# A change to a kernel

A Trainium2 kernel in raw Bass for eight cores. Each change is traced through the code before it is run; then its result is given, and at the end why.

## The inputs

From the reference program:

~~~python
D_MODEL = 2048
BATCH = 4
SEQ = 4096
DEPTH = 1
CHUNK = 64
Q_BLOCK = 128
EPS = 1e-6
NEG_INF = -1e30
ROPE_THETA = 10000.0
MLA_HEADS = 8
Q_LORA = 512
KV_LORA = 256
QK_NOPE = 128
QK_ROPE = 64
V_HEAD = 128
MLA_WIDTH = MLA_HEADS * V_HEAD
FOX_HEADS = 8
FOX_HEAD_DIM = 128
FOX_WIDTH = FOX_HEADS * FOX_HEAD_DIM
MIX_WIDTH = MLA_WIDTH + FOX_WIDTH
IN_SPLITS = (Q_LORA, KV_LORA, QK_ROPE, FOX_WIDTH, FOX_WIDTH, FOX_WIDTH, FOX_HEADS)
IN_DIM = sum(IN_SPLITS)
FFN_HIDDEN = ((8 * D_MODEL // 3 + 255) // 256) * 256
kernel_name = "hybrid_mla_fox_parallel_heads"
def setup_inputs(seed: int = 0) -> dict:
    key = jax.random.key(seed)
    ks = jax.random.split(key, 20)
    def nrm(k, shape, fan_in):
        return jax.random.normal(k, shape, jnp.float32) * fan_in ** -0.5
    def gain(k, shape):
        return 1.0 + 0.02 * jax.random.normal(k, shape, jnp.float32)
    x = jax.random.normal(ks[0], (BATCH, SEQ, D_MODEL), jnp.float32)
    offset = jax.random.randint(ks[1], (BATCH,), 0, 4096, dtype=jnp.int32)
    positions = (jnp.arange(SEQ, dtype=jnp.int32)[None, :] + offset[:, None]).astype(jnp.int32)
    return {
        "x": x,
        "positions": positions,
        "g_attn_norm": gain(ks[2], (DEPTH, D_MODEL)),
        "w_in": nrm(ks[3], (DEPTH, D_MODEL, IN_DIM), D_MODEL),
        "b_forget": jax.random.uniform(ks[4], (DEPTH, FOX_HEADS), jnp.float32, 1.0, 4.0),
        "g_q_lat": gain(ks[5], (DEPTH, Q_LORA)),
        "w_uq": nrm(ks[6], (DEPTH, Q_LORA, MLA_HEADS * (QK_NOPE + QK_ROPE)), Q_LORA),
        "g_kv_lat": gain(ks[7], (DEPTH, KV_LORA)),
        "w_ukv": nrm(ks[8], (DEPTH, KV_LORA, MLA_HEADS * (QK_NOPE + V_HEAD)), KV_LORA),
        "g_out_mla": gain(ks[9], (DEPTH, MLA_WIDTH)),
        "g_out_fox": gain(ks[10], (DEPTH, FOX_WIDTH)),
        "w_out": nrm(ks[11], (DEPTH, MIX_WIDTH, D_MODEL), MIX_WIDTH),
        "g_ffn_norm": gain(ks[12], (DEPTH, D_MODEL)),
        "w_gate": nrm(ks[13], (DEPTH, D_MODEL, FFN_HIDDEN), D_MODEL),
        "w_up": nrm(ks[14], (DEPTH, D_MODEL, FFN_HIDDEN), D_MODEL),
        "w_down": nrm(ks[15], (DEPTH, FFN_HIDDEN, D_MODEL), FFN_HIDDEN),
        "g_final_norm": gain(ks[16], (D_MODEL,)),
    }
~~~

## The kernel

This version passes the check below. Parts that the changes do not touch are left out, as marked.

~~~python
import contextlib
import math
import numpy as np
import concourse.bass as bass
import concourse.mybir as mybir
from concourse.bass_utils import run_bass_kernel_spmd
F32 = mybir.dt.float32
BF16 = mybir.dt.bfloat16
I32 = mybir.dt.int32
U8 = mybir.dt.uint8
AF = mybir.ActivationFunctionType
ALU = mybir.AluOpType
AX = mybir.AxisListType
D = 2048
S = 4096
NB = 32
NO = 16
NT = 8
FF = 5632
NCH = FF // 128
EPS = 1e-6
QSCALE = 1.0 / math.sqrt(192.0)
FSCALE = 1.0 / math.sqrt(128.0)
PI = float(np.pi)
NEG = -1.0e30
MAGIC = 12582912.0
C1 = 6.28125
C2 = 2 * PI - 6.28125
ARENA_BYTES = 212224
# ... lines 30 to 32 left out
    def __init__(self, sem):
        self.sem = sem
        self.n = 0
        self.total = 0
        self.value = {}
        Signal.every.append(self)
    def up(self, *keys, by=1):
        self.n += by
        if Signal.counting:
            self.total = self.n
            for key in keys:
                self.value[key] = self.n
        return self.sem, by
    def landed(self, *keys):
        return self.up(*keys, by=16)
    def at(self, key):
        if Signal.counting:
            return self.sem, 0
        return self.sem, self.value[key]
    def now(self):
        return self.sem, self.n
    def last(self):
        return self.sem, self.total
class Stream:
    def __init__(self, eng=None):
        self.e = eng
        self.seen = {}
    def wait_ge(self, sem, v):
        if v > self.seen.get(sem.name, 0):
            self.seen[sem.name] = v
            if self.e is not None:
                self.e.wait_ge(sem, v)
    def then_inc(self, sem, by):
        return self
    def matmul(self, out, lhsT, rhs, start, stop):
        return self if self.e is None else self.e.matmul(out, lhsT=lhsT, rhs=rhs, start=start, stop=stop)
    def transpose(self, out, in_, identity):
        return self if self.e is None else self.e.transpose(out=out, in_=in_, identity=identity)
    def activation(self, **kw):
        return self if self.e is None else self.e.activation(**kw)
    def copy(self, out, in_):
        return self if self.e is None else self.e.copy(out=out, in_=in_)
    def tensor_copy(self, out, in_):
        return self if self.e is None else self.e.tensor_copy(out=out, in_=in_)
    def tensor_tensor(self, out, in0, in1, op):
        return self if self.e is None else self.e.tensor_tensor(out=out, in0=in0, in1=in1, op=op)
    def tensor_scalar(self, out, in0, scalar1, scalar2=None, op0=ALU.mult, **kw):
        return self if self.e is None else self.e.tensor_scalar(out=out, in0=in0, scalar1=scalar1, scalar2=scalar2, op0=op0, **kw)
    def scalar_tensor_tensor(self, out, in0, scalar, in1, op0, op1):
        return self if self.e is None else self.e.scalar_tensor_tensor(out=out, in0=in0, scalar=scalar, in1=in1, op0=op0, op1=op1)
    def tensor_reduce(self, out, in_, op):
        return self if self.e is None else self.e.tensor_reduce(out=out, in_=in_, axis=AX.X, op=op)
    def reciprocal(self, out, in_):
        return self if self.e is None else self.e.reciprocal(out=out, in_=in_)
    def memset(self, ap, v):
        return self if self.e is None else self.e.memset(ap, v)
    def dma_start(self, out, in_):
        return self if self.e is None else self.e.dma_start(out=out, in_=in_)
def blk_n(m, ty):
    return (m // 4) * 8 + ty * 4 + m % 4
def slot_of(t):
    return t if t < 2 else (t - 1) % 2
def before_in_slot(t):
    return {2: 1, 3: 0, 4: 2, 5: 3, 6: 4, 7: 5}.get(t)
# ... lines 97 to 103 left out
    def take(n, us, lag=1.5):
        out = []
        for i in range(n):
            b = min(range(7), key=lambda x: free[x])
            now[0] += us
            free[b] = now[0] + lag
            former.append(lies.get(b))
            lies[b] = len(bank)
            out.append(len(bank))
            bank.append(b)
        return out
    def kslot(key):
        stores.append(key)
        return len(stores) - 1
    def load(t, c):
        plan.append(dict(kind="load", t=t, c=c))
    def vec(t, c):
        plan.append(dict(kind="vec", t=t, c=c))
    def psq(t, c):
        now[0] += 0.9
        plan.append(dict(kind="psq", t=t, c=c))
    def nat(t):
        plan.append(dict(kind="nat", t=t, uses=take(1, 0.3)))
    def prep(t):
        steps = [(load, 0), (load, 1), (vec, 0), (load, 2), (vec, 1), (psq, 0), (load, 3), (vec, 2), (psq, 1), (vec, 3), (psq, 2), (psq, 3)]
        return [lambda f=f, c=c: f(t, c) for f, c in steps] + [lambda: nat(t)]
    held = {}
    def lat(kind, t):
        d = dict(kind=kind, t=t, uses=take(2, 3.5, 1e6) + take(1, 3.5, 2.5) if kind == "kl" else take(4, 3.5, 1e6), lat=lats[0])
        lats[0] += 1
        if kind == "kl":
            d["store"] = kslot(("kpe", t))
        held[kind, t] = d
        plan.append(d)
    def latn(kind, t):
        d = held[kind, t]
        plan.append(dict(kind=kind + "n", t=t, of=d["uses"][0:2] if kind == "kl" else d["uses"], lat=d["lat"], uses=take(1, 0.9)))
    def latf(kind, t):
        d = held[kind, t]
        of = d["uses"][0:2] if kind == "kl" else d["uses"]
        for i, n in enumerate(of):
            free[bank[n]] = now[0] + 2.5 + 0.7 * i
        plan.append(dict(kind=kind + "f", t=t, of=of, lat=d["lat"]))
    def val(t, blk):
        plan.append(dict(kind="V", t=t, blk=blk, uses=take(3, 2.4, 2.5), v=values[0]))
        values[0] += 1
    def key(t, h):
        plan.append(dict(kind="K", t=t, h=h, uses=take(1, 3.5), store=kslot(("K", h, t))))
    def query(t, h):
        plan.append(dict(kind="Q", t=t, h=h, uses=take(1, 3.5), store=kslot(("Q", h, t // 2))))
    def rope(step):
        plan.append(dict(kind="rope", step=step))
    def queries(t):
        u = [lambda: lat("ql", t), lambda: query(t, 0), lambda: latn("ql", t), lambda: query(t, 1), lambda: latf("ql", t)]
        return u + [lambda h=h: query(t, h) for h in range(2, 8)]
    def tile(t):
        u = [lambda: lat("kl", t), lambda: val(t, 0), lambda: latn("kl", t), lambda: val(t, 1), lambda: latf("kl", t)]
        u += [lambda b=b: val(t, b) for b in range(2, 4)]
        u += [lambda h=h: key(t, h) for h in range(8)]
        return u + (queries(t) if t % 2 == 0 else [])
    def weave(main, side):
        n, m, j = len(main), len(side), 0
        for i, f in enumerate(main):
            f()
            while j < m and (j + 1) * n <= (i + 1) * m:
                side[j]()
                j += 1
# ... lines 171 to 198 left out
    early = iter([0, 1, 2, 4, 5, 6, 3])
# ... lines 200 to 207 left out
    plan.append(dict(kind="cb", uses=take(1, 0.3)))
    return plan, stores, bank, former
HORD = list(range(8, 16)) + list(range(8))
def attention_units():
    units = []
    for hi, hh in enumerate(HORD):
# ... lines 214 to 254 left out
def attention_schedule():
# ... lines 256 to 259 left out
    U = len(units)
# ... lines 261 to 293 left out
    def due(step):
        return total * max(0, step - 10) / 560.0
# ... lines 296 to 302 left out
        plan.append(dict(kind="pv", u=u, group=groups[0]))
# ... lines 304 to 310 left out
    def follow(step):
        now = [d for s, d in later if s <= step]
        later[:] = [(s, d) for s, d in later if s > step]
        for d in now:
            if d["kind"] == "tr":
                d["use"] = take(1, d["u"]["hh"] < 8)[0]
            plan.append(d)
# ... lines 318 to 338 left out
    def one():
        b = turn[0] % 8
        turn[0] += 1
        before = held.get(b)
        held[b] = number[0]
        number[0] += 1
        return b, held[b], before
    def put(kind, **kw):
        plan.append(dict(kind=kind, **kw))
    def mix(j, ct, half, last):
        put("mix", j=j, ct=ct, half=half, first=half == 1, last=last, use=one())
    def transposes(j):
        put("tr", j=j, uses=[one(), one()])
# ... lines 352 to 392 left out
def weight_slot(tg, c):
    if tg == 1 and c < 4:
        return 3 + c
    return {NCH - 2: 1, NCH - 1: 2}.get(c, c % 3)
def down_slot(tg, n):
    return (n - 33 + 8) % 11 if tg == 0 and n >= 33 else n % 11
def before_of(slots):
    out, seen = [], {}
    for n, s in enumerate(slots):
        out.append(seen.get(s))
        seen[s] = n
    return out
def build_program():
    nc = bass.Bass("TRN2", target_bir_lowering=False)
    Signal.every = []
    def din(name, shape, dt=F32):
        return nc.dram_tensor(name, list(shape), dt, kind="ExternalInput").ap()
# ... lines 410 to 417 left out
    w_uqn = din("w_uqn", [128, 4, 1024])
    w_uqp = din("w_uqp", [128, 4, 1024])
# ... lines 420 to 428 left out
    g_out = din("g_out", [D])
# ... lines 430 to 439 left out
    out_d = nc.dram_tensor("out", [S // 2, D], F32, kind="ExternalOutput").ap()
    def scratch(name, shape, dt=BF16):
        return nc.dram_tensor(name, list(shape), dt, kind="Internal").ap()
    KTM = scratch("s_ktm", [8, 128, S])
    KTF = scratch("s_ktf", [8, 128, S])
    VM = scratch("s_vm", [8, 128, NB, 128])
    VF = scratch("s_vf", [8, 128, NB, 128])
    QTN = scratch("s_qtn", [8, 128, S // 2])
    QTP = scratch("s_qtp", [8, 64, S // 2])
    QTF = scratch("s_qtf", [8, 128, S // 2])
    OTS = scratch("s_ots", [8, 128, 16, 256])
    X1S = scratch("s_x1", [8, 128, D], F32)
    H2S = scratch("s_h2", [2, 128, 16, 512])
    KPE = scratch("s_kpe", [64, S])
    ROPE = scratch("s_rope", [3, 32, S], F32)
    CB = scratch("s_cb", [128, 3, 128])
    KVN = scratch("s_kvn", [8, 128, 2, 512])
    QNT = scratch("s_qnt", [4, 128, 4, 512])
# ... lines 458 to 461 left out
    IN, STORES, BANK, FORMER = input_schedule()
    ATT, UNITS, STG, LIES, LAY_THERE = attention_schedule()
    MIX = mixer_schedule()
    SLOT_BEFORE = [before_of([weight_slot(tg, c) for c in range(NCH)]) for tg in range(2)]
    DOWN_BEFORE = [before_of([down_slot(tg, n) for n in range(44)]) for tg in range(2)]
    LAST_USE = {}
    IN_READERS = {}
    STORE_OF = {k: j for j, k in enumerate(STORES)}
    STG_OF = {k: j for j, k in enumerate(STG)}
    with contextlib.ExitStack() as es:
        arena = es.enter_context(nc.sbuf_tensor("arena", [128, ARENA_BYTES], U8))[:]
        ps_all = es.enter_context(nc.psum_tensor("bank", [128, 4096], F32))[:]
        banks = [ps_all[:, i * 512:(i + 1) * 512] for i in range(8)]
        def bf_bank(i):
            return banks[i].bitcast(BF16).rearrange("p (a b) -> p a b", a=8)
        size = {F32: 4, BF16: 2, I32: 4, U8: 1}
        def at(off, shape, dt):
            n = 1
            for s in shape:
                n *= s
            assert off % 64 == 0 and off + n * size[dt] <= ARENA_BYTES, (off, shape)
            v = arena[:, off:off + n * size[dt]].bitcast(dt)
            if len(shape) == 2:
                v = v.rearrange("p (a b) -> p a b", a=shape[0])
            elif len(shape) == 3:
                v = v.rearrange("p (a b c) -> p a b c", a=shape[0], b=shape[1])
            return v
        def sig(name):
            return Signal(es.enter_context(nc.semaphore(name)))
        def sigs(name, n):
            return [sig("%s%d" % (name, i)) for i in range(n)]
# ... lines 493 to 519 left out
        wuqn, wuqp = at(11264, [4, 1024], BF16), at(19456, [4, 1024], BF16)
        kvn, qnt = at(27648, [8, 2, 512], BF16), at(44032, [4, 4, 512], BF16)
        KT = at(64512, [2, S], BF16)
        V = at(80896, [2, NB, 130], BF16)
# ... lines 524 to 526 left out
        QP = at(118016, [2, S // 2], BF16)
        gout = at(126208, [D], F32)
        PT = at(134400, [8, 512], BF16)
# ... lines 530 to 546 left out
        cq = (at(172288, [2, 512], F32), at(187648, [2, 512], F32))
# ... lines 548 to 567 left out
        pe_in, pe_at, pe_up, pe_ff = sig("pe_in"), sig("pe_at"), sig("pe_up"), sig("pe_ff")
        ac_in, ac_at, ac_ff = sig("ac_in"), sig("ac_at"), sig("ac_ff")
        dv_in, dv_at, dv_ff = sig("dv_in"), sig("dv_at"), sig("dv_ff")
# ... lines 571 to 574 left out
        l_upw, l_kvn, l_qnt = l_wvf, l_wfk, l_wkl
        l_tri, l_maskM, l_maskF, l_gout, l_kpe, s_cb = sig("l_tri"), sig("l_maskM"), sig("l_maskF"), sig("l_gout"), sig("l_kpe"), sig("s_cb")
        l_KT, l_V = [sigs("l_KT%d_" % i, 4) for i in range(2)], [sigs("l_V%d_" % i, 4) for i in range(2)]
        l_QT, l_cb, l_QP = sigs("l_QT", 2), sigs("l_cb", 2), sigs("l_QP", 2)
        l_cq, s_stg, s_vs2, s_OT = sigs("l_cq", 2), sigs("s_stg", 4), sigs("s_vs2", 4), sigs("s_OT", 2)
# ... lines 580 to 590 left out
        SIDE_READER = {}
# ... lines 592 to 597 left out
        MIX_READER = {}
# ... lines 599 to 606 left out
        FIRST_HALF = {d["t"] * 4 + d["blk"]: d["use"] for d in ATT if d["kind"] == "v" and d["hf"] == 0}
        LAST_LATENT = max(d["use"] for d in ATT if d["kind"] in ("v", "kn", "qn", "qp"))
        LAST_UNIT = {u["hi"]: u["id"] for u in UNITS}
        V_OF = {d["t"] * 4 + d["blk"]: d["v"] for d in IN if d["kind"] == "V"}
        LAT_OF = {(d["kind"], d["t"]): d["lat"] for d in IN if d["kind"] in ("kl", "ql")}
# ... lines 612 to 614 left out
        LAST_IN = [max(n for n in range(len(BANK)) if BANK[n] == b) for b in range(7)]
        LAST_Q = [d["uses"][0] for d in IN if d["kind"] == "Q"][-1]
        END_IN = max(n for d in IN for n in d.get("uses", ()))
        def own_v(ap):
            return ap.rearrange("p (g o i) h -> p g o i h", g=4, o=2)[:, :, 0]
        def oth_v(ap):
            return ap.rearrange("p (g o i) h -> p g o i h", g=4, o=2)[:, :, 1]
        def g4(ap):
            return ap.rearrange("p (g i) h -> p g i h", g=4)
        def pe_program(pe):
            def bank_for(n):
                if FORMER[n] is not None:
                    for reader in IN_READERS[FORMER[n]]:
                        pe.wait_ge(*reader.at(("bank", FORMER[n])))
                return banks[BANK[n]]
            def side_for(n):
                if LAY_THERE[n] is not None:
                    pe.wait_ge(*SIDE_READER[LAY_THERE[n]].at(("free", LAY_THERE[n])))
                return LIES[n]
            pe.wait_ge(*dv_in.at("onesb"))
            for d in IN:
# ... lines 636 to 694 left out
                elif kind == "cb":
                    n = d["uses"][0]
                    b = bank_for(n)
                    pe.wait_ge(*dv_in.at("rel"))
                    pe.transpose(b[:, 0:128], rel.rearrange("p h a -> p (h a)"), identf).then_inc(*pe_in.up(("acc", n)))
            first_unit = True
            for d in ATT:
# ... lines 702 to 749 left out
                elif kind == "tr":
# ... lines 751 to 753 left out
                    for q in range(4):
                        m = pe.transpose(bf_bank(b)[:, q, :], obf[:, gs, q], identb)
                    m.then_inc(*pe_up.up(("side", d["use"]), ("tr", g)))
                elif kind == "v":
                    b, hf, blk = side_for(d["use"]), d["hf"], d["blk"]
                    pe.wait_ge(*l_upw[1].at("up"))
                    pe.wait_ge(*l_kvn[d["t"]].at("l"))
                    for k in range(2):
                        m = pe.matmul(banks[b], kvn[:, d["t"], k, blk * 128:(blk + 1) * 128], wkv[:, k, hf * 512:(hf + 1) * 512], k == 0, k == 1)
                    m.then_inc(*pe_up.up(("side", d["use"])))
                elif kind == "kn":
                    b, h = side_for(d["use"]), d["h"]
                    pe.wait_ge(*l_upw[0].at("up"))
                    pe.wait_ge(*l_kvn[d["t"]].at("l"))
                    for k in range(2):
                        m = pe.matmul(banks[b], wkn[:, k, h * 128:(h + 1) * 128], kvn[:, d["t"], k], k == 0, k == 1)
                    m.then_inc(*pe_up.up(("side", d["use"])))
                elif kind in ("qn", "qp"):
                    b, g = side_for(d["use"]), d["g"]
                    w, o = (wuqn, d["h"] * 128) if kind == "qn" else (wuqp, d["half"] * 512 + d["c"] * 128)
                    pe.wait_ge(*l_upw[2 if kind == "qn" else 3].at("up"))
                    pe.wait_ge(*l_qnt[g].at("l"))
                    for k in range(4):
# ... lines 777 to 783 left out
            def mix_bank(use):
                if use[2] is not None:
                    pe.wait_ge(*MIX_READER[use[2]].at(("bank", use[2])))
                return banks[use[0]]
            for d in MIX:
# ... lines 789 to 801 left out
                elif kind == "tr":
                    j = d["j"]
                    pe.wait_ge(*dv_ff.at(("hn", j)))
                    for half in range(2):
                        mix_bank(d["uses"][half])
                        for kq in range(8):
                            k = half * 8 + kq
                            m = pe.transpose(bf_bank(d["uses"][half][0])[:, kq, :], hn2[:, j % 2, k * 128:(k + 1) * 128], identb)
                        m.then_inc(*pe_ff.up(("tr", j, half)))
                elif kind in ("gate", "up"):
                    tg, c, tt = d["tg"], d["c"], d["tt"]
# ... lines 813 to 844 left out
        def act_program(ac):
            ac.dma_start(gat, g_attn).then_inc(*l_gat.landed("g"))
            ac.dma_start(bfg, b_fg.partition_broadcast(128)).then_inc(*l_cst.landed())
            ac.dma_start(invf, invf_d).then_inc(*l_invf.landed("f"))
            ac.dma_start(dlt, dlt_d.rearrange("p (a n) -> p a n", a=2)).then_inc(*l_cst.landed())
            ac.dma_start(gq, g_q).then_inc(*l_cst.landed())
            ac.dma_start(gkv, g_kv).then_inc(*l_cst.landed("all"))
            for q in range(4):
                ac.dma_start(pos_i[q * 32:(q + 1) * 32, :], pos_d[q * 1024:(q + 1) * 1024].partition_broadcast(32)).then_inc(*l_pos.landed("pos"))
            for d in IN:
                kind, t = d["kind"], d.get("t")
# ... lines 856 to 870 left out
                elif kind == "rope" and d["step"] == 3:
                    for ri, tl in enumerate((cosT, sinT, t1)):
                        if ri == 0:
                            ac.wait_ge(*ac_in.at("cos"))
                        else:
                            ac.wait_ge(*dv_in.at(("rope", ri)))
                        for q in range(4):
                            ac.dma_start(ROPE[ri][:, q * 1024:(q + 1) * 1024], tl[q * 32:(q + 1) * 32, :]).then_inc(*l_rope.landed("rope"))
                elif kind == "psq" and d["c"] == 3:
                    p = before_in_slot(t)
# ... lines 881 to 887 left out
                elif kind in ("kl", "ql"):
                    if d["lat"] > 0:
                        ac.wait_ge(*s_lat.at(d["lat"] - 1))
                    for i, n in enumerate(d["uses"][0:2] if kind == "kl" else d["uses"]):
                        ac.wait_ge(*pe_in.at(("acc", n)))
                        ac.activation(out=lst[:, i], in_=banks[BANK[n]], func=AF.Square).then_inc(*ac_in.up(("zq", d["lat"], i)))
                elif kind in ("kln", "qln"):
# ... lines 895 to 898 left out
                elif kind == "V":
                    v, n = d["v"] % 2, d["uses"]
                    rs = rnat[:, s, d["blk"]:d["blk"] + 1]
                    if d["v"] >= 2:
                        ac.wait_ge(*s_v[v].at(d["v"] - 2))
                    ac.wait_ge(*dv_in.at(("rnat", t)))
                    ac.wait_ge(*pe_in.at(("acc", n[0])))
                    ac.activation(out=vst[:, v, 0:344], in_=banks[BANK[n[0]]][:, 0:344], func=AF.Identity, scale=rs).then_inc(*ac_in.up(("bank", n[0])))
                    ac.wait_ge(*pe_in.at(("acc", n[2])))
                    ac.activation(out=vst[:, v, 688:1024], in_=banks[BANK[n[2]]][:, 0:336], func=AF.Identity, scale=rs).then_inc(*ac_in.up(("bank", n[2])))
                elif kind == "early" and d["part"] != 3:
                    ac.wait_ge(*pe_in.at(("acc", LAST_Q)))
                    tile_loads(ac, d["part"] // 4, d["part"] % 4)
                    if d["part"] == 2:
                        q_load(ac, 0)
                elif kind == "seam":
                    ac.wait_ge(*dv_in.at("z"))
                    ac.activation(out=lpos, in_=z, func=AF.Exp, scale=-1.0).then_inc(*ac_in.up("expz"))
                    ac.wait_ge(*ac_in.at("expz"))
                    ac.wait_ge(*dv_in.at("oneb"))
                    ac.activation(out=lpos, in_=lpos, func=AF.Ln, bias=oneb, scale=1.0).then_inc(*ac_in.up("lpos"))
                elif kind == "chain":
                    ac.wait_ge(*dv_in.at("rel"))
                    ac.activation(out=wrel.rearrange("p a h -> p h a"), in_=rel, func=AF.Exp).then_inc(*ac_in.up("wrel"))
            ac.wait_ge(*pe_in.at(("acc", END_IN)))
            for d in ATT:
                kind = d["kind"]
# ... lines 926 to 950 left out
            for d in MIX:
# ... lines 952 to 961 left out
                elif kind == "tr":
# ... lines 963 to 966 left out
                    for half in range(2):
                        ac.wait_ge(*pe_ff.at(("tr", j, half)))
                        ac.copy(h2T[:, i // 4, half * 8:(half + 1) * 8, i % 4 * 128:(i % 4 + 1) * 128], bf_bank(d["uses"][half][0])).then_inc(*ac_ff.up(("h2T", j), ("bank", d["uses"][half][1])))
                elif kind == "gate":
# ... lines 971 to 991 left out
        def dve_program(dv):
# ... lines 993 to 998 left out
            for d in IN:
                kind, t = d["kind"], d.get("t")
                s = slot_of(t) if t is not None else 0
                if kind == "vec":
                    c, n = d["c"], t * 4 + d["c"]
                    p = before_in_slot(t)
                    if p is not None:
                        dv.wait_ge(*pe_in.at(("acc", LAST_USE[p])))
                    dv.wait_ge(*l_gat.at("g"))
                    dv.wait_ge(*l_x[n % 2].at(n))
# ... lines 1009 to 1041 left out
                elif kind == "nat":
                    n, p = d["uses"][0], before_in_slot(t)
                    if p is not None:
                        dv.wait_ge(*ac_in.at(("bank", [e["uses"][2] for e in IN if e["kind"] == "V" and e["t"] == p][-1])))
                        dv.wait_ge(*dv_in.at(("bank", [e["uses"][2] for e in IN if e["kind"] == "V" and e["t"] == p][-1])))
                    dv.wait_ge(*pe_in.at(("acc", n)))
                    dv.tensor_copy(rnat[:, s], banks[BANK[n]][:, 0:4]).then_inc(*dv_in.up(("bank", n), ("rnat", t)))
                elif kind == "kl":
                    n, j = d["uses"][2], d["store"]
                    dv.wait_ge(*pe_in.at(("acc", n)))
                    dv.wait_ge(*l_cs.at(t))
                    if t > 0:
# ... lines 1054 to 1065 left out
                elif kind in ("kln", "qln"):
# ... lines 1067 to 1070 left out
                    if kind == "kln":
                        dv.wait_ge(*dv_in.at(("kpe", t)))
                    dv.wait_ge(*pe_in.at(("acc", n)))
                    dv.tensor_tensor(fac, banks[BANK[n]], rbc[:, s], ALU.mult).then_inc(*dv_in.up(("bank", n)))
                    dv.wait_ge(*dv_in.now())
# ... lines 1076 to 1084 left out
                elif kind == "V":
# ... lines 1086 to 1089 left out
                    dv.wait_ge(*dv_in.at(("rnat", t)))
                    dv.wait_ge(*pe_in.at(("acc", n[1])))
                    dv.tensor_scalar(vst[:, v, 344:688], banks[BANK[n[1]]][:, 0:344], rs).then_inc(*dv_in.up(("bank", n[1])))
                    dv.wait_ge(*ac_in.at(("bank", n[2])))
                    dv.tensor_scalar(flog[:, t * 4 + d["blk"], :], banks[BANK[n[2]]][:, 336:344], rs).then_inc(*dv_in.up(("bank", n[2])))
                elif kind == "early" and d["part"] == 0:
                    dv.wait_ge(*pe_in.at(("acc", LAST_Q)))
                    for sl in range(2):
                        dv.memset(V[:, sl, :, 128:130], 1.0).then_inc(*dv_in.up("vones"))
                elif kind in ("K", "Q"):
# ... lines 1100 to 1102 left out
                    dv.wait_ge(*ac_in.at(("rbc", t)))
                    dv.wait_ge(*pe_in.at(("acc", n)))
                    if kind == "K":
                        dv.tensor_tensor(kst[:, j % 4], banks[BANK[n]], rbc[:, s], ALU.mult).then_inc(*dv_in.up(("bank", n)))
# ... lines 1107 to 1115 left out
                elif kind == "chain":
                    bt, bo = d["uses"]
                    dv.wait_ge(*pe_in.at(("acc", bo)))
                    dv.tensor_copy(tbc.rearrange("p n h -> p (n h)"), banks[BANK[bo]][:, 0:256]).then_inc(*dv_in.up(("bank", bo)))
                    dv.tensor_copy(negc.rearrange("p n h -> p (n h)"), banks[BANK[bt]][:, 0:256]).then_inc(*dv_in.up(("bank", bt)))
# ... lines 1121 to 1139 left out
                elif kind == "cb":
                    n = d["uses"][0]
                    dv.wait_ge(*pe_in.at(("acc", n)))
                    dv.tensor_copy(relT, banks[BANK[n]][:, 0:128]).then_inc(*dv_in.up(("bank", n)))
                    dv.wait_ge(*pe_in.at(("acc", d["uses"][0])))
                    for k in range(3):
                        dv.wait_ge(*dv_in.now())
# ... lines 1147 to 1150 left out
            for d in ATT:
# ... lines 1152 to 1177 left out
                elif kind == "norm":
# ... lines 1179 to 1188 left out
                    elif part == 1:
                        dv.wait_ge(*l_gout.at("g"))
                        if gr >= 2:
                            dv.wait_ge(*pe_up.at(("tr", gr - 2)))
                        dv.wait_ge(*dv_at.at(("unit", gr)))
                        dv.tensor_tensor(obf[:, gs], of3, gout[:, hh * 128:(hh + 1) * 128].unsqueeze(1).broadcast_to([128, 4, 128]), ALU.mult).then_inc(*dv_at.up(("obf", gr)))
                    elif part == 2:
                        if gr >= 1:
# ... lines 1197 to 1207 left out
                    dv.tensor_copy(OTh[:, u["hi"] % 2, u["g"] * 512:(u["g"] + 1) * 512], bf_bank(LIES[d["use"]])[:, 0:4, :].rearrange("p a b -> p (a b)")).then_inc(*dv_at.up(("side", d["use"]), ("free", d["use"])))
# ... lines 1209 to 1223 left out
                elif kind == "qp":
                    j, half = d["stg"], d["half"]
                    dv.wait_ge(*l_cq[d["g"] % 2].at(d["g"]))
                    if (d["g"], d["c"]) != (0, 0):
                        dv.wait_ge(*dv_at.at(("qp", d["c"] - 1, d["g"]) if d["c"] else ("qp", 3, d["g"] - 1)))
                    dv.wait_ge(*pe_up.at(("side", d["use"])))
                    dv.scalar_tensor_tensor((qa, qb)[half], banks[LIES[d["use"]]], QSCALE, cq[d["g"] % 2][:, half], ALU.mult, ALU.mult).then_inc(*dv_at.up(("side", d["use"]), ("free", d["use"])))
                    if half == 1:
                        if j >= 4:
                            dv.wait_ge(*s_stg[j % 4].at(STG[j - 4]))
                        dv.wait_ge(*dv_at.now())
                        dv.tensor_tensor(stg[:, j % 4], qa, qb, ALU.add).then_inc(*dv_at.up(("qp", d["c"], d["g"])))
            dv.wait_ge(*dv_at.now())
            dv.tensor_reduce(ssum, ssq_att.rearrange("p a (g h) -> p (a g) h", g=2), ALU.add).then_inc(*dv_at.up("ssum"))
            for d in MIX:
                kind, tg = d["kind"], d.get("tg")
                if kind == "mix":
# ... lines 1241 to 1245 left out
                    if half == 0:
                        dv.wait_ge(*dv_ff.at(("part", j, ct)))
                    dv.scalar_tensor_tensor(xv, banks[d["use"][0]], rstd_att[:, 2 * a + half:2 * a + half + 1], xv, ALU.mult, ALU.add).then_inc(*dv_ff.up(("part", j, ct) if half == 1 else ("res", j), ("bank", d["use"][1])))
                elif kind == "hn":
                    j = d["j"]
                    dv.wait_ge(*ac_ff.at(("rs2", j)))
                    dv.wait_ge(*l_gff.at("g"))
                    if j >= 2:
                        dv.wait_ge(*pe_ff.at(("tr", j - 2, 1)))
                    dv.scalar_tensor_tensor(hn2[:, j % 2], x1[j % 8], rs2[:, j:j + 1], gffn, ALU.mult, ALU.mult).then_inc(*dv_ff.up(("hn", j)))
                elif kind == "up":
# ... lines 1257 to 1286 left out
        def pool_program(po):
# ... lines 1288 to 1291 left out
                elif h == 5:
                    for i in range(4):
                        po.dma_start(wkl[:, i * 4:(i + 1) * 4], w_kl[:, i * 4:(i + 1) * 4]).then_inc(*l_wkl[i].landed("w"))
            for i in range(4):
                po.dma_start(wvf[:, i * 4:(i + 1) * 4], w_vf[:, i * 4:(i + 1) * 4]).then_inc(*l_wvf[i].landed("w"))
            po.dma_start(wql, w_ql).then_inc(*l_wql.landed("w"))
            po.wait_ge(*l_rope.at("rope"))
            for h in range(8):
                po.dma_start(wfq[:, h], w_fq[h]).then_inc(*l_wfq[h].landed("w"))
            po.wait_ge(*pe_in.at(("acc", AFTER_V7)))
            po.dma_start(wkv, w_kv).then_inc(*l_upw[1].landed("up"))
            for t in range(NT):
                po.wait_ge(*s_lat.at(LAT_OF["kl", t]))
                po.dma_start(kvn[:, t], KVN[t]).then_inc(*l_kvn[t].landed("l"))
                if t == 0:
                    po.dma_start(maskF, maskF_d.rearrange("p (a b c) -> p a b c", a=2, b=2)).then_inc(*l_maskF.landed("m"))
                    po.dma_start(maskM, maskM_d.rearrange("p (a b c) -> p a b c", a=2, b=2)).then_inc(*l_maskM.landed("m"))
                    po.memset(onesr, 0.0).then_inc(*po_z.up())
                    po.wait_ge(*po_z.now())
                    po.memset(onesr[0:3], 1.0).then_inc(*po_z.up())
                    po.wait_ge(*pe_in.at(("acc", K7_1)))
                    po.wait_ge(*po_z.now())
                    po.memset(cbr.rearrange("p s q -> p (s q)"), 0.0).then_inc(*po_z.up("ones"))
                    po.wait_ge(*pe_in.at(("acc", K7_6)))
                    po.dma_start(wkn, w_kn).then_inc(*l_upw[0].landed("up"))
                    po.dma_start(wuqn, w_uqn).then_inc(*l_upw[2].landed("up"))
                    po.dma_start(wuqp, w_uqp).then_inc(*l_upw[3].landed("up"))
                if t % 2 == 0:
                    po.wait_ge(*s_lat.at(LAT_OF["ql", t]))
                    po.dma_start(qnt[:, t // 2], QNT[t // 2]).then_inc(*l_qnt[t // 2].landed("l"))
            po.wait_ge(*pe_in.at(("acc", END_IN)))
            for j in range(len(STORES)):
                if STORES[j][0] == "kpe":
                    po.wait_ge(*s_k[j % 4].at(STORES[j]))
            for sg in s_k + s_v + [s_lat]:
                po.wait_ge(*sg.last())
            po.wait_ge(*dv_in.at("cparts"))
            for sl in range(2):
                po.wait_ge(*po_z.now())
                po.memset(QP[64:128, sl, :], 0.0).then_inc(*po_z.up())
            po.wait_ge(*po_z.now())
            po.memset(kpeT[64:128, :], 0.0).then_inc(*po_z.up("zeros"))
            po.dma_start(kpeT[0:64, :], KPE).then_inc(*l_kpe.landed("k"))
            def wo_load(ct, half):
                po.dma_start(wo[ct][half], w_out[ct][:, half * 8:(half + 1) * 8]).then_inc(*l_wo[ct][half].landed("wo"))
            def gate_load(tg, c):
                s, before = weight_slot(tg, c), SLOT_BEFORE[tg][c]
                if before is not None:
                    po.wait_ge(*pe_ff.at(("gate", tg, before, 1)))
                po.dma_start(wg[s], w_gate[c]).then_inc(*l_wg[s].landed((tg, c)))
                if before is not None:
                    po.wait_ge(*pe_ff.at(("up", tg, before, 1)))
                po.dma_start(wu[s], w_up[c]).then_inc(*l_wu[s].landed((tg, c)))
            po.wait_ge(*pe_up.at(("side", LAST_LATENT)))
            for sg in s_vs2:
                po.wait_ge(*sg.last())
            for k in range(8):
                po.wait_ge(*pe_at.at(("pv", [u["id"] for u in UNITS if u["hi"] == 8 + k][14])))
                wo_load(k % 4, 1 - k // 4)
            po.wait_ge(*pe_ff.at(("mixed", 13)))
            gate_load(0, 0)
            gate_load(0, 1)
            po.wait_ge(*pe_ff.at(("mixed", 15)))
            for tg in range(2):
                if tg == 1:
                    po.wait_ge(*pe_ff.at(("group", 0, 3, 0)))
                    gate_load(1, 4)
                    for c in range(4):
                        po.wait_ge(*pe_ff.at(("group", 0, 3, 5 + c)))
# ... lines 1361 to 1367 left out
                for n in range(44):
# ... lines 1369 to 1373 left out
                    po.dma_start(wd[s], w_down[n]).then_inc(*l_wd[s].landed((tg, n)))
        def tile_loads(q, hi, i):
            hh = HORD[hi]
            fox, h, sl = hh >= 8, hh % 8, hi % 2
            Ksrc, Vsrc = (KTF, VF) if fox else (KTM, VM)
            for t in (2 * i, 2 * i + 1):
                if fox:
                    j = STORE_OF["K", h, t]
                    q.wait_ge(*s_k[j % 4].at(STORES[j]))
                else:
                    j = STG_OF["kn", h, t]
                    q.wait_ge(*s_stg[j % 4].at(STG[j]))
            q.dma_start(KT[:, sl, i * 1024:(i + 1) * 1024], Ksrc[h][:, i * 1024:(i + 1) * 1024]).then_inc(*l_KT[sl][i].landed(hi))
            for n in range(i * 8, i * 8 + 8):
                if fox:
                    q.wait_ge(*s_v[V_OF[n] % 2].at(V_OF[n]))
                else:
                    q.wait_ge(*s_vs2[n % 4].at(n))
            q.wait_ge(*dv_in.at("vones"))
            q.dma_start(V[:, sl, i * 8:(i + 1) * 8, 0:128], Vsrc[h][:, i * 8:(i + 1) * 8]).then_inc(*l_V[sl][i].landed(hi))
        def q_load(q, hi):
            hh = HORD[hi]
            fox, h, sl = hh >= 8, hh % 8, hi % 2
            for g in range(4):
                if fox:
                    j = STORE_OF["Q", h, g]
                    q.wait_ge(*s_k[j % 4].at(STORES[j]))
                else:
                    j = STG_OF["qn", h, g]
                    q.wait_ge(*s_stg[j % 4].at(STG[j]))
            q.dma_start(QTs[sl], (QTF if fox else QTN)[h]).then_inc(*l_QT[sl].landed(hi))
        def head_loads(q, hi):
            hh = HORD[hi]
            fox, h, sl = hh >= 8, hh % 8, hi % 2
            if hi >= 2:
                q.wait_ge(*pe_at.at(("pv", LAST_UNIT[hi - 2])))
            if hi >= 2:
                for i in range(4):
                    tile_loads(q, hi, i)
            elif hi == 1:
                tile_loads(q, 1, 3)
            if hi >= 1:
                q_load(q, hi)
            if fox:
                q.wait_ge(*s_cb.at("cb"))
                q.wait_ge(*po_z.at("ones"))
                q.dma_start(cbr[0:3, sl].rearrange("p (a t) -> p a t", a=NO), CB[h * 16:(h + 1) * 16].rearrange("a p t -> p a t")).then_inc(*l_cb[sl].landed(hi))
            else:
                for g in range(4):
                    j = STG_OF["qp", h // 2, g]
                    q.wait_ge(*s_stg[j % 4].at(STG[j]))
                q.wait_ge(*po_z.at("zeros"))
                q.dma_start(QP[0:64, sl, :], QTP[h]).then_inc(*l_QP[sl].landed(hi))
        def sp_program(sp):
# ... lines 1428 to 1430 left out
            for d in IN:
# ... lines 1432 to 1438 left out
                elif kind == "kl":
# ... lines 1440 to 1442 left out
                    for i, ri in enumerate((0, 0, 2, 1)):
                        sp.dma_start(cs[i * 32:(i + 1) * 32, :], ROPE[ri][:, t * 512:(t + 1) * 512]).then_inc(*l_cs.landed(t))
                    j = d["store"]
                    sp.wait_ge(*dv_in.at(("kpe", t)))
# ... lines 1447 to 1454 left out
                    v, n = d["v"] % 2, t * 4 + d["blk"]
                    sp.wait_ge(*ac_in.at(("bank", d["uses"][2])))
                    sp.wait_ge(*dv_in.at(("bank", d["uses"][1])))
                    sp.dma_start(VF_s[:, n], vst[:, v].rearrange("p (h d) -> p h d", h=8)).then_inc(*s_v[v].landed(d["v"]))
                elif kind in ("K", "Q"):
                    j, h = d["store"], d["h"]
                    sp.wait_ge(*dv_in.at(("bank", d["uses"][0])))
                    dst = KTF[h][:, t * 512:(t + 1) * 512] if kind == "K" else QTF[h][:, (t // 2) * 512:(t // 2 + 1) * 512]
                    sp.dma_start(dst, kst[:, j % 4]).then_inc(*s_k[j % 4].landed(STORES[j]))
                elif kind == "early" and d["part"] == 3:
                    tile_loads(sp, 0, 3)
                elif kind == "cb":
                    sp.wait_ge(*dv_in.at("cparts"))
                    sp.dma_start(CB, cparts).then_inc(*s_cb.landed("cb"))
            def OT_load(p, half):
                sp.dma_start(OTp[p % 2][:, half * 8:(half + 1) * 8], OTS[(p + 4) % 8][:, half * 8:(half + 1) * 8]).then_inc(*l_OTp[p % 2][half].landed(p))
            def x_load(j):
                a = (8 + j) % 16
                sp.dma_start(x1[j % 8], x_own[a * 128:(a + 1) * 128, :]).then_inc(*l_x1[j % 8].landed(("x", j)))
            def table_load(g):
                for j, rows in enumerate(((0, 0, 0, 0), (2, 1, 2, 1))):
                    for i, ri in enumerate(rows):
                        sp.dma_start(cq[g % 2][i * 32:(i + 1) * 32, j], ROPE[ri][:, g * 1024:g * 1024 + 512]).then_inc(*l_cq[g % 2].landed(g))
            sp.wait_ge(*pe_in.at(("acc", END_IN)))
            head_loads(sp, 0)
            head_loads(sp, 1)
            sp.dma_start(gout, g_out.partition_broadcast(128)).then_inc(*l_gout.landed("g"))
            table_load(0)
            table_load(1)
            for d in ATT:
                kind = d["kind"]
                if kind == "heads":
                    head_loads(sp, d["hi"])
                elif kind == "tr" and d["u"]["g"] == 0:
                    hi = d["u"]["hi"]
                    sp.wait_ge(*dv_at.at(("side", d["use"])))
                    sp.dma_start(OTS_v[:, d["u"]["hh"]], OTh[:, hi % 2].rearrange("p (j t) -> p j t", j=8)).then_inc(*s_OT[hi % 2].landed(hi))
                    if hi == 9:
                        for sl in range(2):
                            sp.wait_ge(*s_OT[sl].at(6 + sl))
                        sp.wait_ge(*pe_at.at(("pv", LAST_UNIT[8])))
                        OT_load(0, 1)
                elif kind == "qtab" and 1 <= d["g"] < 3:
                    sp.wait_ge(*dv_at.at(("qp", 3, d["g"] - 1)))
                    table_load(d["g"] + 1)
                elif kind == "v" and d["hf"] == 1:
                    n = d["t"] * 4 + d["blk"]
                    sp.wait_ge(*ac_at.at(("side", d["use"])))
                    sp.wait_ge(*dv_at.at(("side", FIRST_HALF[n])))
                    sp.dma_start(VM_s[:, n], vs2[:, n % 4].rearrange("p (h d) -> p h d", h=8)).then_inc(*s_vs2[n % 4].landed(n))
                elif kind in ("kn", "qn"):
                    j, h = d["stg"], d["h"]
                    sp.wait_ge(*dv_at.at(("side", d["use"])))
                    dst = KTM[h][:, d["t"] * 512:(d["t"] + 1) * 512] if kind == "kn" else QTN[h][:, d["g"] * 512:(d["g"] + 1) * 512]
                    sp.dma_start(dst, stg[:, j % 4]).then_inc(*s_stg[j % 4].landed(STG[j]))
                elif kind == "qp" and d["half"] == 1:
                    j, c, g = d["stg"], d["c"], d["g"]
                    sp.wait_ge(*dv_at.at(("qp", c, g)))
                    sp.dma_start(QTP_f[c * 128:(c + 1) * 128, g * 512:(g + 1) * 512], stg[:, j % 4]).then_inc(*s_stg[j % 4].landed(STG[j]))
            sp.wait_ge(*pe_at.at(("pv", UNITS[-1]["id"])))
# ... lines 1515 to 1521 left out
            OT_load(1, 0)
            sp.dma_start(gffn, g_ffn.partition_broadcast(128)).then_inc(*l_gff.landed("g"))
            for j in range(2, 8):
                x_load(j)
# ... lines 1526 to 1540 left out
            sp.wait_ge(*pe_ff.at(("group", 0, 3, 2)))
            sp.dma_start(gfin[0], g_fin.partition_broadcast(128)).then_inc(*l_gfi.landed(0))
            for tt in range(2):
                sp.wait_ge(*pe_ff.at(("group", 0, 3, 6 + 4 * tt)))
# ... lines 1545 to 1551 left out
            sp.wait_ge(*dv_ff.at(("gated", 1, NCH - 1, 1)))
            sp.dma_start(gfin[1], g_fin.partition_broadcast(128)).then_inc(*l_gfi.landed(1))
            for i in range(8):
                w = 512 if i == 7 else D
# ... lines 1556 to 1573 left out
def own_blocks(par):
    r = []
    for j in range(8):
        r += [4 * j, 4 * j + 3] if par == 0 else [4 * j + 1, 4 * j + 2]
    return r
def key_order(par):
    ow, ot = own_blocks(par), own_blocks(1 - par)
    r = []
    for g in range(4):
        r += ow[4 * g:4 * g + 4] + ot[4 * g:4 * g + 4]
    return r
# ... lines 1585 to 1609 left out
_NC_CACHE = {}
def _kmaj(w):
    k = w.shape[0] // 128
    return np.ascontiguousarray(w.reshape(k, 128, w.shape[1]).transpose(1, 0, 2))
def _heads(w):
    return np.ascontiguousarray(w.reshape(16, 128, 8, 128).transpose(2, 1, 0, 3))
# ... lines 1616 to 1666 left out
~~~

## The check

Each version is built for the chip and then run in the instruction-level simulator with its race detector on. The run must end, and the outputs must be finite and agree with the reference within bounds. A version can fail by a data race, a semaphore race, a deadlock, NaN or inf, wrong values, a read of memory that it has not written, or a refusal by the build. The simulator fills memory that was never written with NaN and refuses most reads of bytes that still belong to an earlier tile.

## Change 1, to the kernel above

~~~diff
--- before.py
+++ after.py
@@ -908,7 +908,8 @@
                     ac.activation(out=vst[:, v, 688:1024], in_=banks[BANK[n[2]]][:, 0:336], func=AF.Identity, scale=rs).then_inc(*ac_in.up(("bank", n[2])))
                 elif kind == "early" and d["part"] != 3:
                     ac.wait_ge(*pe_in.at(("acc", LAST_Q)))
-                    tile_loads(ac, d["part"] // 4, d["part"] % 4)
+                    if d["part"] < 4:
+                        tile_loads(ac, 0, d["part"])
                     if d["part"] == 2:
                         q_load(ac, 0)
                 elif kind == "seam":
@@ -1314,11 +1315,12 @@
                     po.memset(cbr.rearrange("p s q -> p (s q)"), 0.0).then_inc(*po_z.up("ones"))
                     po.wait_ge(*pe_in.at(("acc", K7_6)))
                     po.dma_start(wkn, w_kn).then_inc(*l_upw[0].landed("up"))
-                    po.dma_start(wuqn, w_uqn).then_inc(*l_upw[2].landed("up"))
-                    po.dma_start(wuqp, w_uqp).then_inc(*l_upw[3].landed("up"))
                 if t % 2 == 0:
                     po.wait_ge(*s_lat.at(LAT_OF["ql", t]))
                     po.dma_start(qnt[:, t // 2], QNT[t // 2]).then_inc(*l_qnt[t // 2].landed("l"))
+            po.wait_ge(*s_cb.at("cb"))
+            po.dma_start(wuqn, w_uqn).then_inc(*l_upw[2].landed("up"))
+            po.dma_start(wuqp, w_uqp).then_inc(*l_upw[3].landed("up"))
             po.wait_ge(*pe_in.at(("acc", END_IN)))
             for j in range(len(STORES)):
                 if STORES[j][0] == "kpe":
@@ -1332,6 +1334,20 @@
             po.wait_ge(*po_z.now())
             po.memset(kpeT[64:128, :], 0.0).then_inc(*po_z.up("zeros"))
             po.dma_start(kpeT[0:64, :], KPE).then_inc(*l_kpe.landed("k"))
+            def table_load(g):
+                for j, rows in enumerate(((0, 0, 0, 0), (2, 1, 2, 1))):
+                    for i, ri in enumerate(rows):
+                        po.dma_start(cq[g % 2][i * 32:(i + 1) * 32, j], ROPE[ri][:, g * 1024:g * 1024 + 512]).then_inc(*l_cq[g % 2].landed(g))
+            table_load(0)
+            head_loads(po, 1)
+            po.dma_start(gout, g_out.partition_broadcast(128)).then_inc(*l_gout.landed("g"))
+            table_load(1)
+            for d in ATT:
+                if d["kind"] == "heads" and d["hi"] < 8:
+                    head_loads(po, d["hi"])
+                elif d["kind"] == "qtab" and 1 <= d["g"] < 3:
+                    po.wait_ge(*dv_at.at(("qp", 3, d["g"] - 1)))
+                    table_load(d["g"] + 1)
             def wo_load(ct, half):
                 po.dma_start(wo[ct][half], w_out[ct][:, half * 8:(half + 1) * 8]).then_inc(*l_wo[ct][half].landed("wo"))
             def gate_load(tg, c):
@@ -1407,11 +1423,9 @@
             fox, h, sl = hh >= 8, hh % 8, hi % 2
             if hi >= 2:
                 q.wait_ge(*pe_at.at(("pv", LAST_UNIT[hi - 2])))
-            if hi >= 2:
+            if hi >= 1:
                 for i in range(4):
                     tile_loads(q, hi, i)
-            elif hi == 1:
-                tile_loads(q, 1, 3)
             if hi >= 1:
                 q_load(q, hi)
             if fox:
@@ -1471,19 +1485,11 @@
             def x_load(j):
                 a = (8 + j) % 16
                 sp.dma_start(x1[j % 8], x_own[a * 128:(a + 1) * 128, :]).then_inc(*l_x1[j % 8].landed(("x", j)))
-            def table_load(g):
-                for j, rows in enumerate(((0, 0, 0, 0), (2, 1, 2, 1))):
-                    for i, ri in enumerate(rows):
-                        sp.dma_start(cq[g % 2][i * 32:(i + 1) * 32, j], ROPE[ri][:, g * 1024:g * 1024 + 512]).then_inc(*l_cq[g % 2].landed(g))
             sp.wait_ge(*pe_in.at(("acc", END_IN)))
             head_loads(sp, 0)
-            head_loads(sp, 1)
-            sp.dma_start(gout, g_out.partition_broadcast(128)).then_inc(*l_gout.landed("g"))
-            table_load(0)
-            table_load(1)
             for d in ATT:
                 kind = d["kind"]
-                if kind == "heads":
+                if kind == "heads" and d["hi"] >= 8:
                     head_loads(sp, d["hi"])
                 elif kind == "tr" and d["u"]["g"] == 0:
                     hi = d["u"]["hi"]
@@ -1494,9 +1500,6 @@
                             sp.wait_ge(*s_OT[sl].at(6 + sl))
                         sp.wait_ge(*pe_at.at(("pv", LAST_UNIT[8])))
                         OT_load(0, 1)
-                elif kind == "qtab" and 1 <= d["g"] < 3:
-                    sp.wait_ge(*dv_at.at(("qp", 3, d["g"] - 1)))
-                    table_load(d["g"] + 1)
                 elif kind == "v" and d["hf"] == 1:
                     n = d["t"] * 4 + d["blk"]
                     sp.wait_ge(*ac_at.at(("side", d["use"])))
~~~

### Trace

1. The diff, hunk by hunk.
 - act_program, `early`: the parts from 4 up no longer call `tile_loads`; parts 0 to 2 still load head 0 tiles into KT/V slot 0, signalling `l_KT[0][0..2]` and `l_V[0][0..2]`.
 - pool_program, weights: `wuqn` (bytes 11264 to 19456) and `wuqp` (19456 to 27648) now load after the kvn/qnt loop, behind `s_cb.at("cb")`.
 - pool_program, after the kpe load: `table_load(0)`, `head_loads(po, 1)`, gout, `table_load(1)`, then a loop over ATT with `head_loads(po, hi)` for heads below 8 and the `qtab` loads. It touches KT, V, QTs, cbr, cq, gout.
 - head_loads: head 1 now loads all four tiles itself.
 - sp_program: loses `table_load`, head 1, gout and the two table loads; keeps `head_loads(sp, 0)` and only the heads from 8 up.
 - sp_program, second place: the `qtab` branch goes.

2. Early parts. `early = iter([0, 1, 2, 4, 5, 6, 3])`. Parts 0, 1, 2 load on ACT, 3 on SP through `tile_loads(sp, 0, 3)`, and 4, 5, 6 now only wait for LAST_Q. Does head 1 lose any tile? `if hi >= 1: for i in range(4): tile_loads(q, hi, i)` covers i = 0 to 3 on Pool, then `q_load`. All of head 1's bytes have a writer. The removed head 1 loads stood behind LAST_Q; Pool stands behind END_IN, which is no earlier on the PE.

3. The moved weights. Could `s_cb` wait on something Pool owes? SP stores CB after `dv_in.at("cparts")`, inside its IN loop. Pool's wkn, kvn and qnt are all issued before the wait, and the PE uses of wuqn and wuqp are in ATT behind `l_upw[2]` and `l_upw[3]`. No cycle appears in the printed lines. The former occupants of 11264 to 27648 are declared in left-out lines; the move is later than before, so it cannot expose an earlier reader.

4. Names. `head_loads` and `tile_loads` are defined after `pool_program` in the enclosing scope; a closure resolves them when the body is called. Whether that call comes after the definitions is in the left-out lines 1556 to 1573. Pool DMAs write SBUF, which is legal, and there is no cast: the sources and destinations are the ones SP and ACT used.

5. The table loads. `l_cq` is now raised by Pool alone: eight DMAs of 16 per g, so `l_cq[0]` is 128 for g = 0 and 256 for g = 2. Before g = 2, Pool waits for `("qp", 3, 1)`, which on DVE's printed chain follows `("qp", 3, 0)`. Slot 0's readers for g = 0 are therefore done. ROPE was awaited by Pool earlier with `l_rope.at("rope")`. This closes.

6. Semaphore values for split owners. Signal numbers increments in the order in which the programs are traced in the counting pass: `self.n += by` and `self.value[key] = self.n`. A semaphore whose increments come from several programs and are each awaited by their own count gets right thresholds only if the trace order equals the run order. Which semaphores now have several owners?
 - `l_KT[0][0..2]`, `l_V[0][0..2]`: ACT head 0; Pool heads 2, 4, 6; SP heads 8, 10, 12, 14.
 - `l_KT[0][3]`, `l_V[0][3]`: SP head 0; Pool 2, 4, 6; SP 8 to 14.
 - `l_cb[0]`: SP head 0; Pool 2, 4, 6.
 - `l_QT[0]`: ACT head 0; Pool 2, 4, 6; SP 8 to 14.
 - `l_KT[1][i]`, `l_V[1][i]`, `l_QT[1]`: Pool 1, 3, 5, 7; SP 9 to 15.

7. Trace order Pool then SP (the order of the definitions), on `l_KT[0][3]`. Pool's head 2 gets 16, head 4 gets 32, head 6 gets 48; then SP's head 0 gets 64, head 8 gets 80, and so on. At run time the first load is SP's head 0 and raises the semaphore to 16. A consumer of head 0 waits for `at(0)` = 64. The other increments up to 64 are Pool's heads 2, 4 and 6. Head 2 begins with `q.wait_ge(*pe_at.at(("pv", LAST_UNIT[0])))`, that is, the end of head 0. Head 0 cannot finish without its last quarter of keys. `l_cb[0]` repeats it: Pool 16, 32, 48, SP's head 0 at 64, run value 16.

8. Could the other order, SP then Pool, save it? On `l_KT[0][3]` SP gives head 0 16, head 8 32, 10 48, 12 64, 14 80; Pool gives head 2 96. Head 0 passes. Head 2 would wait for 96 while at most 32 can have landed, and SP's head 8 waits for `pv` of `LAST_UNIT[6]`, which lies behind head 2. The cycle moves but stays. No whole-program order gives SP 0, Pool 2 to 6, SP 8 in sequence, because SP's part sits on both sides of Pool's.

9. Why the earlier arrangement is free of this: `l_KT[0][3]` and `l_cb[0]` were SP's alone, and the ACT plus SP mixes put ACT's increments first both in trace and in run. The change is what splits SP around Pool.

10. Where the consumers wait. The PE lines for attention units (702 to 749) are left out, so the quoted `.at(hi)` on `l_KT` and `l_cb` is unseen; the `landed(hi)` keys per head exist for such waits, and the fox score needs both K and cbr. Should a wait be absent, a race would follow instead, but the before-version passes. The driver that fixes the pass order is also left out; step 8 shows that both orders end alike.

11. Remaining places. QP, kpeT and `l_QP` stay with SP for heads 8 to 15, behind `po_z.at("zeros")`, issued before Pool's new loop. gout has one owner, Pool, and DVE waits `l_gout.at("g")`. Pool's wo loads now stand after its ATT loop, whose last waits concern heads 5 and below and early latents; they add no cycle of their own.

12. Weighing. Data regions and hazards appear ordered; the fault is in numbering. The thresholds of `l_KT[0][3]`, `l_V[0][3]` and `l_cb[0]` exceed what can land before the waiter must advance, on every schedule. With Pool traced first the stall should come at head 0, at the last key tile or its cb rows. The likely report is that the simulator stops with engines waiting on each other; a semaphore-race report is less likely, since only one increment reaches the semaphore before the stall.

Verdict before the run: it deadlocks (chance of passing: 5 in 100).

### Result

The version deadlocked.

~~~text
DeadlockException: Deadlock detected!
simulate(): machine quiescent with 5 timeline(s) still parked — deadlock:
  Core 0: PE waits for PL, PL waits for PE.
  Core 0: PE is stuck at I-4516 (EventSemaphore, just before kernel.py:68): l_KT0_3 (Sem160) is 16 and must be >= 64. PL I-31387 (DMACopy, kernel.py:90) would add 16, but comes 7 instructions after I-31380, where PL is stuck; 6 more instructions would add to it.
  Core 0: PL is stuck at I-31380 (EventSemaphore, just before kernel.py:90): pe_at (Sem101) is 45 and must be >= 163. PE I-4522 (Matmult, kernel.py:68) would add 1, but comes 6 instructions after I-4516, where PE is stuck; 1874 more instructions would add to it.
  Core 0: DVE is stuck at I-28586 (EventSemaphore, just before kernel.py:76): pe_up (Sem102) is 6 and must be >= 7. PE I-4525 (Matmult, kernel.py:68) would add 1, but comes 9 instructions after I-4516, where PE is stuck; 249 more instructions would add to it.
  Core 0: SP is stuck at I-32416 (EventSemaphore, just before kernel.py:90): ac_at (Sem105) is 27 and must be >= 31. ACT I-24758 (Activation, kernel.py:72) would add 1, but comes 1 instruction after I-24757, where ACT is stuck; 964 more instructions would add to it.
  Core 0: ACT is stuck at I-24757 (EventSemaphore, just before kernel.py:72): pe_at (Sem101) is 45 and must be >= 46. PE I-4522 (Matmult, kernel.py:68) would add 1, but comes 6 instructions after I-4516, where PE is stuck; 1874 more instructions would add to it.
~~~

## Trying a fix

Steps 6 and 7 found it: `l_KT0_3` is 16, SP's head 0 load, while PE demands 64, its number after Pool's three. PL, stuck on `pe_at` 163, owes head 2's load. SP, ACT and DVE park behind PE. `l_V[0][3]` and `l_cb[0]` carry the same slip; numbers must follow head order.

~~~diff
--- before.py
+++ after.py
@@ -46,4 +46,9 @@
     def landed(self, *keys):
         return self.up(*keys, by=16)
+    def landed_head(self, hi):
+        r = self.landed(hi)
+        if Signal.counting:
+            self.value[hi] = 16 * (hi // 2 + 1)
+        return r
     def at(self, key):
         if Signal.counting:
@@ -1400,5 +1405,5 @@
                     j = STG_OF["kn", h, t]
                     q.wait_ge(*s_stg[j % 4].at(STG[j]))
-            q.dma_start(KT[:, sl, i * 1024:(i + 1) * 1024], Ksrc[h][:, i * 1024:(i + 1) * 1024]).then_inc(*l_KT[sl][i].landed(hi))
+            q.dma_start(KT[:, sl, i * 1024:(i + 1) * 1024], Ksrc[h][:, i * 1024:(i + 1) * 1024]).then_inc(*l_KT[sl][i].landed_head(hi))
             for n in range(i * 8, i * 8 + 8):
                 if fox:
@@ -1407,5 +1412,5 @@
                     q.wait_ge(*s_vs2[n % 4].at(n))
             q.wait_ge(*dv_in.at("vones"))
-            q.dma_start(V[:, sl, i * 8:(i + 1) * 8, 0:128], Vsrc[h][:, i * 8:(i + 1) * 8]).then_inc(*l_V[sl][i].landed(hi))
+            q.dma_start(V[:, sl, i * 8:(i + 1) * 8, 0:128], Vsrc[h][:, i * 8:(i + 1) * 8]).then_inc(*l_V[sl][i].landed_head(hi))
         def q_load(q, hi):
             hh = HORD[hi]
@@ -1418,5 +1423,5 @@
                     j = STG_OF["qn", h, g]
                     q.wait_ge(*s_stg[j % 4].at(STG[j]))
-            q.dma_start(QTs[sl], (QTF if fox else QTN)[h]).then_inc(*l_QT[sl].landed(hi))
+            q.dma_start(QTs[sl], (QTF if fox else QTN)[h]).then_inc(*l_QT[sl].landed_head(hi))
         def head_loads(q, hi):
             hh = HORD[hi]
@@ -1432,5 +1437,5 @@
                 q.wait_ge(*s_cb.at("cb"))
                 q.wait_ge(*po_z.at("ones"))
-                q.dma_start(cbr[0:3, sl].rearrange("p (a t) -> p a t", a=NO), CB[h * 16:(h + 1) * 16].rearrange("a p t -> p a t")).then_inc(*l_cb[sl].landed(hi))
+                q.dma_start(cbr[0:3, sl].rearrange("p (a t) -> p a t", a=NO), CB[h * 16:(h + 1) * 16].rearrange("a p t -> p a t")).then_inc(*l_cb[sl].landed_head(hi))
             else:
                 for g in range(4):
~~~

Each head adds 16 once to each of these semaphores, so heads 0, 2, 4 and 6 now ask for 16, 32, 48 and 64 whichever program is traced first. The `pv` wait of `LAST_UNIT[hi - 2]` orders each later increment after the earlier head's waits. `l_QP` keeps its own count, since it starts at head 8. The risk left is a region whose former reader Pool does not await, or a fault the stall hid in left-out lines. Chance of passing: 82 in 100.

The patched version stopped with an error in the simulator.

~~~text
RuntimeError: Attempt to update semaphore #157 l_KT0_0 in software dma but it must start at 0 and instead its value is 16
~~~

### A second try, on top of the first

The first fault is gone: the head order numbering let PE finish head 0, and Pool came to head 2. Another fault that the stall hid now shows. ACT's head 0 load through `tile_loads(ac, 0, d["part"])` raised `l_KT0_0` to 16. Pool's head 2 DMA is the first software DMA on that semaphore, and the simulator demands that it start at 0. The line that sets it off is `head_loads(po, d["hi"])`. The same slip waits at the other slot 0 semaphores: `l_KT[0][i]`, `l_V[0][i]`, `l_QT[0]`, and `l_cb[0]`, raised by SP. Pool's heads 1 to 7 need semaphores that no ACT or SP load raises. Head 0 and the heads from 8 up move to the long finished `l_gat` and `l_invf`, one per slot, so no semaphore is added; Pool's own numbers then run in order.

~~~diff
--- before.py
+++ after.py
@@ -44,12 +44,14 @@
                 self.value[key] = self.n
         return self.sem, by
+    other = None
+    def owner(self, key):
+        if self.other is None or not isinstance(key, int) or 1 <= key < 8:
+            return self
+        return self.other
     def landed(self, *keys):
-        return self.up(*keys, by=16)
-    def landed_head(self, hi):
-        r = self.landed(hi)
-        if Signal.counting:
-            self.value[hi] = 16 * (hi // 2 + 1)
-        return r
+        s = self.owner(keys[0]) if keys else self
+        return s.up(*keys, by=16)
     def at(self, key):
+        self = self.owner(key)
         if Signal.counting:
             return self.sem, 0
@@ -594,4 +596,7 @@
             if d["kind"] in ("kl", "V", "K", "Q", "ql"):
                 LAST_USE[d["t"]] = d["uses"][-1]
+        for sl, hw in enumerate((l_gat, l_invf)):
+            for sg in l_KT[sl] + l_V[sl] + [l_QT[sl], l_cb[sl]]:
+                sg.other = hw
         SIDE_READER = {}
         for d in ATT:
@@ -1405,5 +1410,5 @@
                     j = STG_OF["kn", h, t]
                     q.wait_ge(*s_stg[j % 4].at(STG[j]))
-            q.dma_start(KT[:, sl, i * 1024:(i + 1) * 1024], Ksrc[h][:, i * 1024:(i + 1) * 1024]).then_inc(*l_KT[sl][i].landed_head(hi))
+            q.dma_start(KT[:, sl, i * 1024:(i + 1) * 1024], Ksrc[h][:, i * 1024:(i + 1) * 1024]).then_inc(*l_KT[sl][i].landed(hi))
             for n in range(i * 8, i * 8 + 8):
                 if fox:
@@ -1412,5 +1417,5 @@
                     q.wait_ge(*s_vs2[n % 4].at(n))
             q.wait_ge(*dv_in.at("vones"))
-            q.dma_start(V[:, sl, i * 8:(i + 1) * 8, 0:128], Vsrc[h][:, i * 8:(i + 1) * 8]).then_inc(*l_V[sl][i].landed_head(hi))
+            q.dma_start(V[:, sl, i * 8:(i + 1) * 8, 0:128], Vsrc[h][:, i * 8:(i + 1) * 8]).then_inc(*l_V[sl][i].landed(hi))
         def q_load(q, hi):
             hh = HORD[hi]
@@ -1423,5 +1428,5 @@
                     j = STG_OF["qn", h, g]
                     q.wait_ge(*s_stg[j % 4].at(STG[j]))
-            q.dma_start(QTs[sl], (QTF if fox else QTN)[h]).then_inc(*l_QT[sl].landed_head(hi))
+            q.dma_start(QTs[sl], (QTF if fox else QTN)[h]).then_inc(*l_QT[sl].landed(hi))
         def head_loads(q, hi):
             hh = HORD[hi]
@@ -1437,5 +1442,5 @@
                 q.wait_ge(*s_cb.at("cb"))
                 q.wait_ge(*po_z.at("ones"))
-                q.dma_start(cbr[0:3, sl].rearrange("p (a t) -> p a t", a=NO), CB[h * 16:(h + 1) * 16].rearrange("a p t -> p a t")).then_inc(*l_cb[sl].landed_head(hi))
+                q.dma_start(cbr[0:3, sl].rearrange("p (a t) -> p a t", a=NO), CB[h * 16:(h + 1) * 16].rearrange("a p t -> p a t")).then_inc(*l_cb[sl].landed(hi))
             else:
                 for g in range(4):
~~~

Pool's semaphores now start at 0 and climb in Pool's own order. Head 0 adds ten loads of 16 to `l_gat`, already at 16, so its waits ask for 176; none of the ten needs PE progress inside head 0. Later heads of a slot stand behind `pv` of the head before in that slot, so no increment runs ahead. The risk is in left-out lines: a consumer using another method than `at`, or another use of `l_gat` or `l_invf`. Chance of passing: 77 in 100.

The patched version passed the check.

The patched version passes (it was not run on a chip), so numbering and the software DMA's start at 0 are both cured; Pool keeps heads 1 to 7. The waits grow coarser: the first of head 0's asks for all ten loads, where each tile had its own count. That slot 1 needed the move was not tested: Pool raised its semaphores first. Calling `l_invf` long finished is a guess at left-out readers.

## Why change 1 failed

`Signal.landed` numbers increments in the order in which the programs are counted, not the order in which DMAs run; this rule is in the code. Before the change Pool raised none of these head semaphores: each slot's last quarter and its cb rows, and `l_QT[1]`, were SP's alone, and the others took ACT's increment first in both orders. A chip would hang as well: the Trainium skill's hang guide lists unsatisfiable semaphore waits as a cause.

The second fault has its own rule, shown by the simulator's refusal: a semaphore has to be at 0 when the first software DMA raises it. The Trainium skill's page on DMA bandwidth and descriptors says likewise that a DMA semaphore must be 0 at its first DMA use. A right count does not meet that rule, since in slot 0 ACT or SP loads head 0 before Pool's first load there; it takes a semaphore that Pool raises from 0.

The trace in hindsight. The forecast of a deadlock was right, and step 7 decided it. Step 5 is false in "Before g = 2, Pool waits for `("qp", 3, 1)`": with `d["g"]` = 1 the wait is `("qp", 3, 0)`, then `table_load(2)`; its conclusion holds, since that key covers the slot's g = 0 readers. Step 11 is false in "QP, kpeT and `l_QP` stay with SP": Pool issues `po.dma_start(kpeT[0:64, :], KPE)`. Step 10 rested on left-out PE lines and the unseen pass order; the result settles the `l_KT` wait and the pass order, while the `l_cb` wait stays unseen. Step 8's other order is not run. Step 6 listed the mixed owners of slot 0 but weighed their numbers alone, and step 12 put the whole fault in numbering; the first try's run showed a second fault in that same mixture, at Pool's first load after ACT's.

To carry over. When DMA issue moves between engine programs that share a counting signal, list each semaphore's increments in counting order and in run order; a program whose increments fall on both sides of another's gives an early consumer a threshold that later loads must fill. Then check who raises each semaphore first: one that software DMAs raise has to be at 0 when they begin.
